# A change to a kernel

A Trainium2 kernel in Tile. Each change is traced through the code before it is run; then its result is given, and at the end why.

## The inputs

From the reference program:

~~~python
D_MODEL = 1024
BATCH = 1
SEQ = 256
DEPTH = 2
BRANCH_WIDTH = 512
N_BRANCHES = 3
SWA_Q_HEADS = 8
SWA_KV_HEADS = 2
SWA_GROUP = SWA_Q_HEADS // SWA_KV_HEADS
SWA_HEAD_DIM = BRANCH_WIDTH // SWA_Q_HEADS
WINDOW = 128
N_BUCKETS = 32
MAX_DISTANCE = 128
CONV_CHANNELS = BRANCH_WIDTH
CONV_WIDTH = 31
MLA_HEADS = 8
MLA_Q_RANK = 256
MLA_KV_RANK = 128
MLA_NOPE_DIM = 64
MLA_ROPE_DIM = 32
MLA_V_DIM = BRANCH_WIDTH // MLA_HEADS
ROPE_THETA = 10000.0
Q_BLOCK = 128
D_FF = 4 * D_MODEL
EPS = 1e-6
NEG_INF = -1e30
IN_SPLIT_SIZES = (
    SWA_Q_HEADS * SWA_HEAD_DIM,
    SWA_KV_HEADS * SWA_HEAD_DIM,
    SWA_KV_HEADS * SWA_HEAD_DIM,
    2 * CONV_CHANNELS,
    MLA_Q_RANK,
    MLA_KV_RANK,
    MLA_ROPE_DIM,
    N_BRANCHES * D_MODEL,
)
IN_COLS = sum(IN_SPLIT_SIZES)
IN_SPLIT_POINTS = tuple(sum(IN_SPLIT_SIZES[: i + 1]) for i in range(len(IN_SPLIT_SIZES) - 1))
GRID_W = 64
CTX_LEN = 256
RET_HEADS = 4
RET_DK = 128
RET_DV = 128
RET_CHUNK = 128
NA_HEADS = 8
def setup_inputs(seed=0):
    out = dict(first_inputs(seed))
    for name, value in second_inputs(seed + 1).items():
        if name != "x":
            out[name + "_2"] = value
    return out
def setup_inputs(seed=0):
    import zlib
    import numpy as np
    out = dict(_drawn_inputs(seed))
    spreads = {}
    factors = {'swa_sinks': 7.705,
     'g_q_norm': 8.0,
     'g_kv_norm': 4.817,
     'b_dw': 2.871,
     'b_conv_ln': 5.753,
     'ctx_2': 3.421,
     'b_mod_2': 5.042,
     'ab_log_decay_2': 28.64,
     'ab_rpb_2': 64.0,
     'pool_scale_2': 5.812,
     'moe_b_r1_2': 40.706,
     'moe_b_r2_2': 46.406}
    for name, (base, spread) in spreads.items():
        noise = np.random.default_rng([zlib.crc32(name.encode()), seed]).standard_normal(out[name].shape)
        drawn = base * np.exp(spread * noise) if base else spread * noise
        out[name] = jnp.asarray(drawn.astype(out[name].dtype))
    for name, factor in factors.items():
        out[name] = (out[name] * factor).astype(out[name].dtype)
    return out
~~~

## The kernel

This version passes the check below. Parts that the changes do not touch are left out, as marked.

~~~python
import math
from contextlib import ExitStack
import numpy as np
import concourse.bass as bass
import concourse.tile as tile
from concourse import mybir
F32 = mybir.dt.float32
F32R = mybir.dt.float32r
BF16 = mybir.dt.bfloat16
U32 = mybir.dt.uint32
I32 = mybir.dt.int32
AF = mybir.ActivationFunctionType
# ... lines 13 to 43 left out
def consts_k():
    return [("ident", np.eye(128)), ("ones", np.ones((128, 128)))]
# ... lines 46 to 144 left out
def host_b(i):
# ... lines 146 to 157 left out
    out["wr"] = np.ascontiguousarray(w.reshape(2, 8, 128, 40).transpose(2, 0, 1, 3)).reshape(128, -1)
# ... lines 159 to 185 left out
def host_a(i):
# ... lines 187 to 212 left out
    out["xT"] = np.ascontiguousarray(np.asarray(i["x"])[0].T.reshape(8, 128, 256).transpose(1, 0, 2))
# ... lines 214 to 232 left out
class K:
# ... lines 234 to 239 left out
    def pool(self, st, name, bufs=1, **kw):
        return st.enter_context(self.tc.tile_pool(name=name, bufs=bufs, reuse_waits="tile", **kw))
# ... lines 242 to 246 left out
    def split(self, raw):
        nc = self.nc
        hi = self.whp.tile([128, 2048], F32R, name="wh")
        nc.scalar.copy(hi, raw)
# ... lines 251 to 259 left out
        nc.tensor.matmul(ps, wh, xh, start=start, stop=False, skip_group_check=True)
        nc.tensor.matmul(ps, wh, xl, start=False, stop=False, skip_group_check=True)
        nc.tensor.matmul(ps, wl, xh, start=False, stop=stop, skip_group_check=True)
    def mmt(self):
        return self.pmm.tile([128, 2, 256], F32, name="mm")
    def smt(self):
        return self.psm.tile([128, 512], F32, name="sm")
# ... lines 267 to 277 left out
    def gproj(self, srcs, x, blocks=4, width=512, kh=4, banks=None, k0=0, last=True):
        nc = self.nc
        banks = banks or [self.mmt() for _ in range(blocks // 2)]
        for s, src in enumerate(srcs):
# ... lines 282 to 285 left out
            for lows in ((0, 1),) if final else ((0,), (1,)):
                for b in range(blocks):
                    for k in range(kh):
                        kk = s * kh + k
                        cs = slice(b * 128, b * 128 + 128)
                        ps = banks[b // 2][:, b % 2, :]
# ... lines 292 to 299 left out
        return banks
    def grows(self, srcs, x):
        nc = self.nc
        banks = [self.mmt().rearrange("p a b -> p (a b)") for _ in range(2)]
        for s, src in enumerate(srcs):
# ... lines 305 to 307 left out
            for b in range(2):
                tk = slice(b * 128, b * 128 + 128)
                for a, w in ((0, wh), (1, wh), (0, wl)):
                    for k in range(4):
                        kk = s * 4 + k
                        nc.tensor.matmul(banks[b], x(a, kk)[:, tk], w[:, k, :], start=(kk == 0 and a == 0 and w is wh),
                                         stop=(kk == 7 and w is wl), skip_group_check=True)
            yield
        return banks
# ... lines 317 to 319 left out
    def split_to(self, src, scale=None, hi=None, lo=None):
        nc = self.nc
        if scale is None:
            nc.scalar.copy(hi, src)
# ... lines 324 to 327 left out
    def rsqrt(self, y, v, w, iters=3):
        nc = self.nc
        a = self.sp.tile([128, w], F32, name=f"rsq{w}")
        nc.vector.tensor_single_scalar(a.bitcast(I32), v.bitcast(I32), 1, op=ALU.logical_shift_right)
        nc.vector.tensor_scalar(y.bitcast(I32), a.bitcast(I32), -1, 0x5F3759DF, op0=ALU.mult, op1=ALU.add)
        for _ in range(iters):
# ... lines 334 to 337 left out
    def s256(self, name, bufs=1):
        return self.sp.tile([128, 256], F32, name=name, bufs=bufs)
    def setup(self):
        nc, t = self.nc, self.t
        self.pmm = self.pool(self.ctx, "pmm", 3, space=PSUM)
        self.pmod = self.pool(self.ctx, "pmod", 1, space=PSUM)
        self.psm = self.pool(self.ctx, "psm", 3, space=PSUM)
        self.pmd = self.pool(self.ctx, "pmd", 1, space=PSUM)
        self.xT = self.cp.tile([128, 8, 256], F32, name="xT")
        for h in range(2):
            nc.sync.dma_start(self.xT[:, 4 * h:4 * h + 4, :], t["xT"][:, 4 * h:4 * h + 4, :])
        ck = self.const(self.cp, consts_k(), "ck", "cK")
        self.ident, self.ones = ck("ident"), ck("ones")
    def open_ab(self):
        st = self.sab = ExitStack()
        self.wp = self.pool(st, "wp", 4)
        self.whp = self.pool(st, "whp", 2)
        self.wlp = self.pool(st, "wlp", 2)
        self.hp = self.pool(st, "hp", 1)
        self.sp = self.pool(st, "sp", 1)
        self.ptp = self.pool(st, "ptp", 3)
    def open_a(self):
        nc, t = self.nc, self.t
        self.sy = ExitStack()
        self.py = self.pool(self.sy, "py", 4, side="right")
        st = self.sa = ExitStack()
        self.pa = self.pool(st, "pa", 1, side="right")
# ... lines 365 to 370 left out
    def a4(self, name, tag, bufs, shape=(128, 4, 256), dt=F32):
# ... lines 372 to 375 left out
        return self.py.tile([128, 4, 256], F32R, name=name, tag="y")
# ... lines 377 to 403 left out
    def t5_bias(self):
        nc, t = self.nc, self.t
        st = ExitStack()
        tp = self.pool(st, "t5", 1, side="right")
# ... lines 408 to 448 left out
        for j in range(6):
            oh = tp.tile([128, 4, 512], BF16, name="oh", bufs=2)
            nc.vector.tensor_scalar(oh, rep[:, :, j * 512:(j + 1) * 512], rel[:, 8:9], None, op0=ALU.is_equal)
            ps = self.smt()
# ... lines 453 to 457 left out
            nc.scalar.copy(ev, ps)
            nc.gpsimd.dma_start(d2[:, :, j * 512:(j + 1) * 512], ev)
        st.close()
# ... lines 461 to 469 left out
    def rms_in(self, gname, l):
# ... lines 471 to 473 left out
        for k in range(8):
            gc = g[:, l * 8 + k:l * 8 + k + 1]
            hi, lo = x(0, k), x(1, k)
            nc.scalar.mul(hi, self.xT[:, k, :], gc)
            nc.vector.scalar_tensor_tensor(lo, self.xT[:, k, :], gc, hi.bitcast(F32), op0=ALU.mult, op1=ALU.subtract)
# ... lines 479 to 487 left out
    def rms_stat(self, r, squares):
        nc = self.nc
        ps = self.smt()
# ... lines 491 to 495 left out
    def square_sum(self, out, part, squares):
        nc = self.nc
        for h in range(4):
            sq = squares((128, 2, 256))
            nc.scalar.activation(sq, self.xT[:, 2 * h:2 * h + 2, :], AF.Square)
# ... lines 501 to 505 left out
        nc.scalar.copy(strips, part)
# ... lines 507 to 509 left out
    def layer_a(self, l):
# ... lines 511 to 517 left out
        first = self.split_ins
# ... lines 519 to 521 left out
        if l == 0:
            self.open_a()
            t5 = self.t5_bias()
            with self.tc.issue_after(first):
                next(t5)
        C, P = self.C, self.P
        rb = self.b2(rinv)
        ua, ug = self.ring("ua"), self.ring("ug")
        for banks, dst in zip(bu, (ua, ug)):
            for b, ps in enumerate(banks):
                mul(dst[:, 2 * b:2 * b + 2, :], ps, rb)
# ... lines 533 to 536 left out
        banks = self.proj([win[l, 2, h] for h in range(2)], xg)
        kT, vT = self.a4("kT", "kT", 1, (128, 256)), self.mp((128, 256))
        mul(kT, banks[0][:, 0, :], rinv)
        mul(vT, banks[0][:, 1, :], rinv)
        ps = self.smt()
        vr = self.sp.tile([128, 2, 128], F32, name="vr")
        for b in range(2):
            nc.tensor.transpose(ps[:, b * 128:(b + 1) * 128], vT[:, b * 128:(b + 1) * 128], self.ident)
        nc.vector.tensor_copy(vr.rearrange("p a b -> p (a b)"), ps[:, 0:256])
        cc = self.ring("cc", (128, 3, 256))
        mul(cc[:, 2, :], banks[1][:, 0, :], rinv)
# ... lines 548 to 550 left out
        mul(kt[64:128, 0, :], banks[1][0:64, 1, :], kr[0:64, :])
        mul(kt[64:128, 1, :], banks[1][64:128, 1, :], kr[64:128, :])
        nc.vector.tensor_add(kf[0][64:128, 0, :], kt[64:128, 0, :], kt[64:128, 1, :])
        ps = self.proj([t["wcq"][l]], xg, blocks=2, width=256, kh=8)[0]
        mul(cc[:, 0:2, :], ps, rb)
# ... lines 556 to 559 left out
        banks = self.proj([win[l, 3, h] for h in range(2)], xg)
        qT = self.a4("qT", "qT", 1)
        for b, ps in enumerate(banks):
            mul(qT[:, 2 * b:2 * b + 2, :], ps, rb)
        if l == 0:
# ... lines 565 to 567 left out
            nc.gpsimd.dma_start(self.wr.rearrange("p l k c -> p (l k c)"), t["wr"])
# ... lines 569 to 573 left out
        def gate(i):
            banks = yield from self.gproj([win[l, 4 + i, h] for h in range(2)], xg)
            g = self.a4("gate", *(("z", 2) if i < 2 else ("gate", 3)))
            for b, ps in enumerate(banks):
                mul(g[:, 2 * b:2 * b + 2, :], ps, rb)
# ... lines 579 to 585 left out
        def branch(n):
            y = ys[n]
            for c in range(2):
                banks = self.proj([t["wbr"][l, 2 * n + c]], lambda part, k: y[part][:, k, :])
                g = gates[2 * n + c]
                for b, ps in enumerate(banks):
# ... lines 592 to 608 left out
        for _ in branch(2):
            pass
        self.through(gate(3))
        for _ in branch(1):
            pass
        for _ in mods:
# ... lines 615 to 619 left out
        for c in range(2):
            banks = self.proj([t["wout"][l, c, h] for h in range(2)], zx)
            for b, ps in enumerate(banks):
                sl = slice(4 * c + 2 * b, 4 * c + 2 * b + 2)
                nc.vector.tensor_add(self.xT[:, sl, :], self.xT[:, sl, :], ps)
        self.dump(f"xm{l}", self.xT)
# ... lines 626 to 631 left out
        self.dump(f"xl{l}", self.xT)
# ... lines 633 to 635 left out
        live = set(range(len(gens)))
# ... lines 637 to 644 left out
    def attend(self, qk, nkeys, scale, bias, sink, pv):
        nc = self.nc
        per = 512 // nkeys
        sm8 = lambda n: self.sp.tile([128, 8], F32, name=n, bufs=2)
        mx, nm, den, rd, es = sm8("mx"), sm8("nm"), sm8("den"), sm8("rd"), sm8("es")
        for g in range(2):
# ... lines 651 to 653 left out
            for hh in range(0, 4, per):
                ps = self.smt()
# ... lines 656 to 665 left out
            nc.vector.tensor_scalar(nm[:, hs], mx[:, hs], -1.0, None, op0=ALU.mult)
            yield
            for i in range(4):
                nc.scalar.activation(pt[:, i, :], pt[:, i, :], AF.Exp, bias=nm[:, h0 + i:h0 + i + 1],
# ... lines 670 to 675 left out
            for kt in range(nkeys // 128):
                ps = self.smt()
                for i in range(4):
                    nc.tensor.transpose(ps[:, i * 128:(i + 1) * 128], pt[:, i, kt * 128:(kt + 1) * 128], self.ident)
                sb = self.ptp.tile([128, 4, 128], F32, name="PT")
                nc.scalar.copy(sb.rearrange("p a b -> p (a b)"), ps)
# ... lines 682 to 685 left out
    def swa(self, l, qT, kT, vr):
# ... lines 687 to 689 left out
        for blk in range(2):
# ... lines 691 to 696 left out
            def pv(g, sbs):
                for kt, sb in enumerate(sbs):
# ... lines 699 to 706 left out
    def mla_norm(self, l, cc):
# ... lines 708 to 710 left out
        ps = self.smt()
# ... lines 712 to 724 left out
    def mla_prep(self, l, cc):
# ... lines 726 to 732 left out
        for hp in range(4):
            pk = self.smt()
            nc.tensor.matmul(pk[:, 0:256], wkv[:, hp * 128:(hp + 1) * 128], cc[:, 2, :], start=True, stop=True)
            for i in range(2):
                h = hp * 2 + i
                nc.scalar.copy(kf[h // 4][0:64, h % 4, :], pk[i * 64:(i + 1) * 64, 0:256])
# ... lines 739 to 742 left out
        for b in range(2):
            pv = self.smt()
            nc.tensor.matmul(pv, cc[:, 2, b * 128:(b + 1) * 128], wkv[:, 512:1024], start=True, stop=True)
            nc.scalar.copy(vr[:, b, :], pv)
        qf = self.qf = [self.a4("qf0", "qf", 2), self.a4("qf1", "qf", 2)]
        for hp in range(4):
            pq = self.smt()
# ... lines 750 to 755 left out
    def mla(self, l):
# ... lines 757 to 759 left out
        for blk in range(2):
# ... lines 761 to 765 left out
            def pv(g, sbs):
                for i in range(4):
                    h = 4 * g + i
                    for kt, sb in enumerate(sbs):
# ... lines 770 to 791 left out
    def conv_tail(self, l, acc):
        nc, P = self.nc, self.P
        ps = self.smt()
        for c in range(4):
            nc.tensor.matmul(ps[:, 0:256], self.ones, acc[:, c, :], start=(c == 0), stop=(c == 3))
        mu = self.s256("mr")
        nc.vector.tensor_scalar(mu, ps[:, 0:256], 1.0 / 512, None, op0=ALU.mult)
        nc.vector.tensor_sub(acc, acc, self.b2(mu, 4))
        sq = self.ring("csq")
        nc.scalar.activation(sq, acc, AF.Square)
        ps = self.smt()
# ... lines 803 to 817 left out
    def mlp(self, l, side):
# ... lines 819 to 821 left out
        acc = [self.smt() for _ in range(3)] + [self.pmd.tile([128, 512], F32, name="md")]
        def up(g):
            banks = self.proj([t["wup"][l, g, h] for h in range(2)], xg)
            hh, hl = self.ytile("hh"), self.ytile("hl")
            for b, ps in enumerate(banks):
# ... lines 827 to 830 left out
                nc.scalar.copy(hh[:, sl, :], r)
# ... lines 832 to 852 left out
        for g in range(1, 8):
# ... lines 854 to 856 left out
            if g == 1:
                ps = self.pmod.tile([128, 2, 256], F32, name="mod")
# ... lines 859 to 864 left out
        for b in range(4):
# ... lines 866 to 868 left out
            nc.vector.tensor_add(self.xT[:, sl, :], self.xT[:, sl, :], tmp)
    def mod_setup(self):
        nc = self.nc
        cv = self.PB("cvec")
        sg = self.sp.tile([128, 16], F32, name="csg")
        nc.scalar.activation(sg, cv, AF.Tanh, scale=0.5)
        nc.vector.scalar_tensor_tensor(sg, sg, 1.0, cv, op0=ALU.add, op1=ALU.mult)
        sc = self.cp.tile([128, 8, 32], F32, name="sc32")
# ... lines 877 to 880 left out
    def mods(self, i):
        nc = self.nc
        w = self.t["wmod"][i].rearrange("(p k) c -> p k c", k=8)
        for g in range(3):
            ps = self.pmod.tile([128, 512], F32, name="mod")
# ... lines 886 to 891 left out
            rows = self.mp((128, 512))
            nc.scalar.copy(rows, ps)
            pt = self.pmod.tile([128, 512], F32, name="mod")
            for j in range(4):
                nc.tensor.matmul(pt[:, j * 8:(j + 1) * 8], rows[:, j * 128:(j + 1) * 128], self.PB("modsel"), start=True,
# ... lines 897 to 907 left out
    def open_b(self):
        st = self.sbx = ExitStack()
        self.pb = self.pool(st, "pb", 1, side="right")
        self.pbn = self.pool(st, "pbn", 1, side="right")
# ... lines 912 to 920 left out
    def decay_tables(self):
        nc = self.nc
        lg = self.lg = self.pb.tile([128, 8], F32, name="lg")
        s8 = lambda n: self.sp.tile([128, 8], F32, name=n)
# ... lines 925 to 963 left out
    def modulated(self, src, sh, sc, hi, lo):
        nc = self.nc
        for k in range(8):
            tmp = self.mp((128, 256))
            nc.vector.tensor_scalar(tmp, src(k), sc[:, k:k + 1], sh[:, k:k + 1], op0=ALU.mult, op1=ALU.add)
            nc.scalar.copy(hi(k), tmp)
# ... lines 970 to 976 left out
    def ctx_part(self):
        nc, t, x = self.nc, self.t, self.cxm
        src = lambda c: [t["wab"][c, h] for h in range(2)]
        kc, vc, kd = (self.n4(n, (128, 2, 512)) for n in ("kc", "vc", "kd"))
        for b, ps in enumerate(self.rows_proj(src(0), x)):
            nc.vector.tensor_copy(kc[:, b, :], ps)
        for b, ps in enumerate(self.rows_proj(src(1), x)):
            nc.vector.tensor_copy(vc[:, b, :], ps)
        wd = self.sp.tile([128, 2, 2, 4], F32, name="cdec")
        lgv = self.lg.rearrange("p (d h) -> p d h", d=2)
        for d in range(2):
            for b in range(2):
                nc.vector.tensor_scalar(wd[:, d, b, :], lgv[:, d, :], self.CB("cpos")[:, 2 * d + b:2 * d + b + 1], None,
                                        op0=ALU.mult)
        nc.scalar.activation(wd, wd, AF.Exp)
        self.St = self.pb.tile([128, 2, 4, 128], F32, name="St")
        for d in range(2):
            nc.vector.tensor_mul(kd.rearrange("p b (h e) -> p (b h) e", h=4), kc.rearrange("p b (h e) -> p (b h) e", h=4),
                                 wd[:, d].rearrange("p b h -> p (b h)")[:, :, None].to_broadcast([128, 8, 128]))
            ps = self.smt()
            for h in range(4):
                for b in range(2):
                    nc.tensor.matmul(ps[:, h * 128:(h + 1) * 128], kd[:, b, h * 128:(h + 1) * 128],
                                     vc[:, b, h * 128:(h + 1) * 128], start=(b == 0), stop=(b == 1),
                                     skip_group_check=True)
            nc.scalar.copy(self.St[:, d].rearrange("p h e -> p (h e)"), ps)
        self.nkc = self.pbn.tile([128, 4, 256], F32, name="nkc")
        for b, ps in enumerate(self.proj(src(2), x)):
            nc.vector.tensor_copy(self.nkc[:, 2 * b:2 * b + 2, :], ps)
        self.nvc = self.pbn.tile([128, 2, 512], F32, name="nvc")
        for b, ps in enumerate(self.rows_proj(src(3), x)):
            nc.vector.tensor_copy(self.nvc[:, b, :], ps)
    def rope_x(self, banks, dst, tab):
        nc = self.nc
        c, s = self.CB(tab + "c"), self.CB(tab + "s")
        for b, ps in enumerate(banks):
            o = dst[:, 2 * b:2 * b + 2, :]
            tmp = self.mp()
            nc.vector.tensor_mul(o, ps, self.b2(c))
            nc.vector.tensor_mul(tmp[0:64], ps[64:128], self.b2(s)[64:128])
            nc.vector.tensor_mul(tmp[64:128], ps[0:64], self.b2(s)[0:64])
            nc.vector.tensor_add(o, o, tmp)
    def mixer(self):
        nc, t = self.nc, self.t
        m = self.mc[0]
        x = self.xhalves()
        self.modulated(lambda k: self.xT[:, k, :], m[:, 0:8], m[:, 8:16], lambda k: x(0, k), lambda k: x(1, k))
        nc.vector.tensor_scalar(self.xT, self.xT, ALPHA, None, op0=ALU.mult)
        src = lambda c: [t["wab"][c, h] for h in range(2)]
        nqT = self.n4("nqT")
        for b, ps in enumerate(self.proj(src(6), x)):
            nc.vector.tensor_copy(nqT[:, 2 * b:2 * b + 2, :], ps)
        nkT = self.n4("nkT")
        for b, ps in enumerate(self.proj(src(2), x)):
            nc.vector.tensor_copy(nkT[:, 2 * b:2 * b + 2, :], ps)
        nv = self.n4("nv", (128, 2, 512))
        for b, ps in enumerate(self.rows_proj(src(3), x)):
            nc.vector.tensor_copy(nv[:, b, :], ps)
        out, args = {}, []
        def g_na():
            out["na"] = yield from self.na(nqT, nkT, nv)
        def g_ret():
            rq, rk = self.n4("rq"), self.n4("rk")
            rv, rg = self.n4("rv", (128, 2, 512)), self.n4("rg", (128, 2, 512))
            self.rope_x((yield from self.gproj(src(4), x)), rq, "q")
            self.rope_x((yield from self.gproj(src(0), x)), rk, "k")
            for b, ps in enumerate((yield from self.grows(src(1), x))):
                nc.vector.tensor_copy(rv[:, b, :], ps)
            for b, ps in enumerate((yield from self.grows(src(5), x))):
                tg = self.mp((128, 512))
                nc.scalar.activation(tg, ps, AF.Tanh, scale=0.5)
                nc.vector.scalar_tensor_tensor(rg[:, b, :], tg, 1.0, ps, op0=ALU.add, op1=ALU.mult)
            args.extend((rq, rk, rv, rg))
        def g_prep():
            yield
            for l in range(2):
                self.route_prep(l)
                yield
        self.weave([(g_na(), 16), (g_ret(), NAW), (g_prep(), 3), (iter(()), 1)])
        out["ret"] = self.through(self.retention(*args))
        for c in range(2):
            banks = None
            for s, key in ((1, "na"), (0, "ret")):
# ... lines 1060 to 1069 stand in the diff
        self.aff, self.mod1, self.mod2, self.rc = {}, {}, {}, {}
        for i, j, m, o in ((0, 0, 0, 24), (0, 1, 1, 0), (1, 0, 1, 24)):
            c = (i * 2 + j) * 8
            gs, bs = g[:, c:c + 8], b[:, c:c + 8]
            sh, sc = self.mc[m][:, o:o + 8], self.mc[m][:, o + 8:o + 16]
            t = self.cp.tile([128, 2, 8], F32, name=f"aff{i}{j}")
            nc.vector.tensor_scalar(t[:, 0, :], gs, ALPHA, None, op0=ALU.mult)
            nc.vector.tensor_scalar(t[:, 1, :], bs, ALPHA, None, op0=ALU.mult)
            self.aff[i, j] = t
            t = (self.cp if j else self.sp).tile([128, 2, 8], F32, name=f"mod{i}{j}")
            nc.vector.tensor_mul(t[:, 0, :], gs, sc)
            nc.vector.tensor_mul(t[:, 1, :], bs, sc)
            nc.vector.tensor_add(t[:, 1, :], t[:, 1, :], sh)
            self.mod1[i, j] = t
    def route_prep(self, l):
        nc = self.nc
        ab, W = self.mod1[l, 0], self.wr[:, l]
        ps = self.smt()
        for k in range(8):
            nc.tensor.matmul(ps[:, 40:80], ab[:, 1, k:k + 1].to_broadcast([128, 128]), W[:, k, :], start=(k == 0), stop=(k == 7))
        rc = self.rc[l] = self.cp.tile([128, 2, 40], F32, name=f"rc{l}")
        nc.vector.tensor_add(rc[:, 1], ps[:, 40:80], self.PB("br")[:, l * 40:(l + 1) * 40])
        nc.vector.tensor_mul(W, W, ab[:, 0, :, None].to_broadcast([128, 8, 40]))
        ps = self.smt()
        for k in range(8):
            nc.tensor.matmul(ps[:, 0:40], self.ones, W[:, k, :], start=(k == 0), stop=(k == 7))
        nc.vector.tensor_copy(rc[:, 0], ps[:, 0:40])
        ps = self.smt()
        nc.tensor.transpose(ps[0:16, 0:128], ab.rearrange("p a k -> p (a k)"), self.ident)
        r = self.mp((128, 128))[0:16]
        nc.vector.tensor_copy(r, ps[0:16, 0:128])
        d = self.t["scr_mod"][l]
# ... lines 1102 to 1123 stand in the diff
        V.tensor_scalar(v, mv[:, :, 1], 1e-5, None, op0=ALU.add)
        self.rsqrt(r, v, 2)
        V.scalar_tensor_tensor(nm, mv[:, :, 0], -1.0, r, op0=ALU.mult, op1=ALU.mult)
        return banks, mv[:, :, 0], r, nm
    def spread(self, ps, cols):
        for b in range(2):
            self.nc.tensor.matmul(ps[:, b * 128:(b + 1) * 128], cols[:, b:b + 1].to_broadcast([128, 128]), self.ident,
                                  start=True, stop=True)
        return self.b2(ps)
    def state(self, i, j, mu, r, ps, order=(0, 1, 2, 3)):
        nc, ha, a = self.nc, self.xT, self.aff[i, j]
        mu, r = self.spread(ps[:, 0, :], mu), self.spread(ps[:, 1, :], r)
        for h in order:
            sl = slice(2 * h, 2 * h + 2)
            nc.vector.tensor_sub(ha[:, sl, :], ha[:, sl, :], mu)
            nc.vector.tensor_mul(ha[:, sl, :], ha[:, sl, :], r)
            for k in (2 * h, 2 * h + 1):
                nc.scalar.activation(ha[:, k, :], ha[:, k, :], AF.Identity, bias=a[:, 1, k:k + 1], scale=a[:, 0, k:k + 1])
# ... lines 1142 to 1148 stand in the diff
                cs = slice(c * 512, (c + 1) * 512)
                V.scalar_tensor_tensor(o[:, c], banks[b][c], mu[:, b:b + 1], self.gb[:, 0, cs], op0=ALU.subtract, op1=ALU.mult)
                V.scalar_tensor_tensor(o[:, c], o[:, c], r[:, b:b + 1], self.gb[:, 1, cs], op0=ALU.mult, op1=ALU.add)
                nc.sync.dma_start(out[b * 128:(b + 1) * 128, cs], o[:, c])
    def na(self, nqT, nkT, nv):
        nc = self.nc
        yh, yl = self.ytile("nah"), self.ytile("nal")
        s8 = lambda n: self.sp.tile([128, 8], F32, name=n, bufs=2)
        stat = [[s8(n) for n in ("den", "mx", "nm", "rd")] for _ in range(2)]
        Ps, yps = {}, {}
        def front(u):
            blk, h = u // 8, u % 8
            den, mx, nm, rd = stat[blk]
            pr = slice((h % 2) * 64, (h % 2) * 64 + 64)
            hc = slice(h, h + 1)
            q = nqT[pr, h // 2, blk * 128:(blk + 1) * 128]
            ps = self.smt()
            nc.tensor.matmul(ps[:, 0:256], q, nkT[pr, h // 2, :], start=True, stop=True)
            nc.tensor.matmul(ps[:, 256:512], q, self.nkc[pr, h // 2, :], start=True, stop=True)
            P = Ps[u] = self.ptp.tile([128, 512], F32, name="nP", tag="PT")
            nc.vector.scalar_tensor_tensor(P[:, 0:256], ps[:, 0:256], 0.125, self.nb[:, blk, h, :], op0=ALU.mult, op1=ALU.add)
            nc.vector.tensor_scalar(P[:, 256:512], ps[:, 256:512], 0.125, None, op0=ALU.mult)
            nc.vector.tensor_reduce(mx[:, hc], P, axis=AX.X, op=ALU.max)
            nc.vector.tensor_scalar(nm[:, hc], mx[:, hc], -1.0, None, op0=ALU.mult)
            nc.scalar.activation(P, P, AF.Exp, bias=nm[:, hc], accum_out=den[:, hc])
            nc.vector.reciprocal(rd[:, hc], den[:, hc])
            nc.vector.tensor_scalar(P, P, rd[:, hc], None, op0=ALU.mult)
        def back(u):
            blk, h = u // 8, u % 8
            pr = slice((h % 2) * 64, (h % 2) * 64 + 64)
            if h == 0:
                yps[blk] = self.pmd.tile([128, 4, 128], F32, name="md")
            P = Ps.pop(u)
            pt = self.smt()
            for kt in range(4):
                nc.tensor.transpose(pt[:, kt * 128:(kt + 1) * 128], P[:, kt * 128:(kt + 1) * 128], self.ident)
            sb = self.pbn.tile([128, 4, 128], F32, name="nPT", bufs=2)
            nc.scalar.copy(sb.rearrange("p a b -> p (a b)"), pt)
            for kt in range(4):
                v = nv[:, kt, h * 64:(h + 1) * 64] if kt < 2 else self.nvc[:, kt - 2, h * 64:(h + 1) * 64]
                nc.tensor.matmul(yps[blk][pr, h // 2, :], v, sb[:, kt, :], start=(kt == 0), stop=(kt == 3),
                                 skip_group_check=True)
            if h == 7:
                sl = slice(blk * 128, (blk + 1) * 128)
                self.split_to(yps[blk], hi=yh[:, :, sl], lo=yl[:, :, sl])
        front(0)
        front(1)
        for u in range(16):
            yield
            if u < 14:
                front(u + 2)
            back(u)
        return yh, yl
    def retention(self, rq, rk, rv, rg):
        nc, CB = self.nc, self.CB
        o = self.n4("oret", (128, 2, 512))
        w = self.s256("mr")
        st = w[:, 0:48].rearrange("p (b h k) -> p b h k", b=2, h=4)
        mv = w[:, 48:64].rearrange("p (b h k) -> p b h k", b=2, h=4)
        va, r = w[:, 64:72], w[:, 72:80]
        ops = [self.pmod.tile([128, 512], F32, name="mod"), self.pmd.tile([128, 512], F32, name="md")]
        parts = {}
        def front(h):
            att, qd = self.mp(), self.pb.tile([128, 2, 256], F32, name="qd", bufs=2)
            ps = self.smt().rearrange("p (a b) -> p a b", a=2)
            for j in range(2):
                nc.tensor.matmul(ps[:, j, :], rk[:, h, j * 128:(j + 1) * 128], rq[:, h, :], start=True, stop=True)
            nc.vector.tensor_mul(att, ps, self.MT[:, h])
            for d in range(2):
                nc.scalar.activation(qd[:, d, :], CB("qpos")[:, d * 256:(d + 1) * 256], AF.Exp,
                                     scale=self.lg[:, d * 4 + h:d * 4 + h + 1])
            nc.vector.tensor_mul(qd, qd, self.b2(rq[:, h, :]))
            parts[h] = att, qd
        def back(h):
            att, qd = parts.pop(h)
            for b in range(2):
                tk = slice(b * 128, (b + 1) * 128)
                out = ops[b][:, h * 128:(h + 1) * 128]
                for j in range(2):
                    nc.tensor.matmul(out, att[:, j, tk], rv[:, j, h * 128:(h + 1) * 128], start=(j == 0), stop=False,
                                     skip_group_check=True)
                for d in range(2):
                    nc.tensor.matmul(out, qd[:, d, tk], self.St[:, d, h, :], start=False, stop=(d == 1),
                                     skip_group_check=True)
        front(0)
        for h in range(4):
            yield
            if h < 3:
                front(h + 1)
            back(h)
            for b in range(2):
                hs = slice(h * 128, (h + 1) * 128)
                nc.vector.bn_stats(st[:, b, h, :], ops[b][:, hs])
                nc.vector.bn_aggr(mv[:, b, h, :], st[:, b, h, :])
                nc.vector.scalar_tensor_tensor(o[:, b, hs], ops[b][:, hs], mv[:, b, h, 0:1], rg[:, b, hs], op0=ALU.subtract,
                                               op1=ALU.mult)
        nc.vector.tensor_scalar(va.rearrange("p (b h) -> p b h", b=2), mv[:, :, :, 1], 1e-5, None, op0=ALU.add)
        self.rsqrt(r, va, 8)
        yield
        yh, yl = self.ytile("rth"), self.ytile("rtl")
        for b in range(2):
            o4 = o[:, b].rearrange("p (h e) -> p h e", h=4)
            nc.vector.tensor_mul(o4, o4, r[:, 4 * b:4 * b + 4, None].to_broadcast([128, 4, 128]))
            ps = self.smt().rearrange("p (a b) -> p a b", a=4)
            for h in range(4):
                nc.tensor.transpose(ps[:, h, :], o[:, b, h * 128:(h + 1) * 128], self.ident)
            sl = slice(b * 128, (b + 1) * 128)
            self.split_to(ps, 0.5, hi=yh[:, :, sl], lo=yl[:, :, sl])
        return yh, yl
    def pool_prep(self):
        nc, t = self.nc, self.t
        self.plw = self.pc.tile([128, 4, 2, 256], F32, name="plw")
        nc.gpsimd.dma_start(self.plw.rearrange("p g k c -> p (g k c)"), t["poolw"])
        self.band = self.pc.tile([128, 4, 2, 136], F32, name="band")
        nc.gpsimd.dma_start(self.band.rearrange("p g b c -> p (g b c)"), t["cP"])
        for g in range(4):
            for k in range(2):
                kk = 2 * g + k
                nc.gpsimd.tensor_scalar(self.plw[:, g, k, :], self.plw[:, g, k, :], self.mod1[0, 1][:, 0, kk:kk + 1], None,
                                        op0=ALU.mult)
        self.pls2 = self.sp.tile([128, 8], F32, name="pls2")
        nc.vector.tensor_mul(self.pls2, self.PB("psc"), self.mc[1][:, 16:24])
    def pool_mixer(self):
        nc, ha = self.nc, self.xT
        V = nc.vector
        banks, mu, r, nm = self.rows()
        xr = self.trp.tile([128, 2, 1024], F32, name="xr", tag="tr")
        for c in (1, 0):
            cs = slice(c * 512, (c + 1) * 512)
            nc.scalar.activation(xr[:, 0, cs], banks[0][c], AF.Identity, bias=nm[:, 0:1], scale=r[:, 0:1])
            V.tensor_scalar(xr[:, 1, cs], banks[1][c], mu[:, 1:2], r[:, 1:2], op0=ALU.subtract, op1=ALU.mult)
        self.state(0, 1, mu, r, self.pmd.tile([128, 2, 256], F32, name="md"), (3, 2, 1, 0))
        zs = {}
        def window(g):
            ps = self.smt().rearrange("p (a b) -> p a b", a=2)
            for k in range(2):
                kk = 2 * g + k
                for b in range(2):
                    nc.tensor.matmul(ps[:, k, b * 120:b * 120 + 136], xr[:, b, kk * 128:(kk + 1) * 128], self.band[:, g, b, :],
                                     start=(k + b == 0), stop=(b == 1), skip_group_check=True)
            zs[g] = self.hdp.tile([128, 2, 256], F32, name="plz", tag="hT" if g % 2 else "hd")
            nc.scalar.copy(zs[g], ps)
        def mix(g):
            ps = self.smt().rearrange("p (a b) -> p a b", a=2)
            for e in range(2):
                for k in range(2):
                    nc.tensor.matmul(ps[:, e, :], self.plw[:, g, k, e * 128:(e + 1) * 128], zs[g][:, k, :], start=(k == 0),
                                     stop=(k == 1))
            for e in range(2):
                kk = 2 * g + e
                V.scalar_tensor_tensor(ha[:, kk, :], ps[:, e, :], self.pls2[:, kk:kk + 1], ha[:, kk, :], op0=ALU.mult,
                                       op1=ALU.add)
        window(3)
        window(2)
        mix(3)
        window(1)
        mix(2)
# ... lines 1306 to 1312 stand in the diff
        flat = lambda ps: ps.rearrange("p a b -> p (a b)")
# ... lines 1314 to 1326 stand in the diff
            nc.tensor.transpose(psl[:, b * 40:b * 40 + 40], lT[:, b * 128:(b + 1) * 128], self.ident[0:40, 0:40])
        rc, lgt, nr = self.rc[l], sm("lgt", 40), sm("nr", 40)
        for b in range(2):
            V.tensor_scalar(nr[:, b], rc[:, 0], nm[:, b:b + 1], None, op0=ALU.mult)
            V.tensor_add(nr[:, b], nr[:, b], rc[:, 1])
# ... lines 1332 to 1338 stand in the diff
                                     scale=r[:, b:b + 1])
        def top(x, n, name):
            m8, i8, ix = sm(name + "m", 8), sm(name + "i", 8, U32), sm(name + "x", n)
            for b in range(2):
                V.max(m8[:, b], x[:, b])
                V.max_index(i8[:, b], m8[:, b], x[:, b])
            V.tensor_copy(ix, i8[:, :, 0:n])
            return m8, ix
        gm, gi = top(lgt[:, :, 0:8], 1, "g")
        off, le = sm("off", 4), sm("le", 32)
        for b in range(2):
            V.tensor_scalar(off[:, b], iota[:, 0:4], gi[:, b], -1.0e38, op0=ALU.not_equal, op1=ALU.mult)
        for b in range(2):
            V.tensor_tensor(le[:, b].rearrange("p (g e) -> p g e", g=4), lgt[:, b, 8:40].rearrange("p (g e) -> p g e", g=4),
                            off[:, b, :, None].to_broadcast([128, 4, 8]), op=ALU.add)
        em, ei = top(le, 2, "e")
        A, o2 = sm("selA", 32, BF16), sm("o2", 32)
        for b in range(2):
            V.tensor_scalar(o2[:, b], iota[:, 0:32], ei[:, b, 1:2], None, op0=ALU.is_equal)
        for b in range(2):
            V.scalar_tensor_tensor(A[:, b], iota[:, 0:32], ei[:, b, 0:1], o2[:, b], op0=ALU.is_equal, op1=ALU.add)
        ps = self.smt()
        nc.tensor.matmul(ps[:, 0:64], self.trib, A.rearrange("p b e -> p (b e)"), start=True, stop=False, skip_group_check=True)
        nc.tensor.matmul(ps[:, 32:64], self.oneb, A[:, 0], start=False, stop=True, skip_group_check=True)
        pos = sm("pos", 32)
        V.tensor_scalar(pos, A, -1.0, 1000.0, op0=ALU.add, op1=ALU.mult)
        V.tensor_add(pos, pos, ps[:, 0:64].rearrange("p (b e) -> p b e", b=2))
        dms = [None] * 16
        def dispatch(p):
            d = self.dmp.tile([128, 2, 2, 64], F32, name="Dm")
            V.tensor_tensor(d, CC("iota")[:, None, None, 0:64].to_broadcast([128, 2, 2, 64]),
                            pos[:, :, 2 * p:2 * p + 2, None].to_broadcast([128, 2, 2, 64]), op=ALU.is_equal)
            dms[p] = d.rearrange("p b e s -> p b (e s)")
        xsel, sct, wsl = [None] * 16, [None] * 16, [None] * 16
        def gather(p):
            dispatch(p)
            xsel[p] = self.xsp.tile([128, 8, 128], F32, name="xs")
        def gather_half(p, h):
            ps = self.pmod.tile([128, 4, 128], F32, name="mod") if h else self.mmt().rearrange("p a b -> p (a b)").rearrange(
                "p (k s) -> p k s", k=4)
            for k in range(4):
                kk = h * 4 + k
                for b in range(2):
                    nc.tensor.matmul(ps[:, k, :], tr[:, b, kk * 128:(kk + 1) * 128], dms[p][:, b], start=(b == 0),
                                     stop=(b == 1))
            ab = self.mod2[l]
            for k in range(4):
                kk = h * 4 + k
                if k % 2:
                    nc.scalar.activation(xsel[p][:, kk, :], ps[:, k, :], AF.Identity, bias=ab[:, 1, kk:kk + 1],
                                         scale=ab[:, 0, kk:kk + 1])
                else:
                    V.tensor_scalar(xsel[p][:, kk, :], ps[:, k, :], ab[:, 0, kk:kk + 1], ab[:, 1, kk:kk + 1], op0=ALU.mult,
                                    op1=ALU.add)
        def scatter(p):
            d = dms[p]
            ps = self.pmod.tile([128, 2, 256], F32, name="mod")
            for b in range(2):
                nc.tensor.transpose(ps[:, 0, b * 128:(b + 1) * 128], d[:, b], self.ident)
            for b in range(2):
                nc.tensor.matmul(ps[:, 1, 0:2], d[:, b], comb[:, b, 2 * p:2 * p + 2], start=(b == 0), stop=(b == 1),
                                 skip_group_check=True)
            s = self.scp.tile([128, 256], F32R, name="sct")
            w = self.scp.tile([128, 1], F32, name="wsl")
            V.tensor_copy(s, ps[:, 0, :])
            V.tensor_copy(w[0:64], ps[0:64, 1, 0:1])
            V.tensor_copy(w[64:128], ps[64:128, 1, 1:2])
            sct[p], wsl[p] = s, w
        wts = self.wts
        late = []
        def gateup(p):
            x = xsel[p]
            outs = []
            for j in range(2):
                ps = flat(self.mmt())
                for k in range(8):
                    for e in range(2):
                        mm = nc.tensor.matmul(ps[e * 64:(e + 1) * 64, :], x[:, k, e * 64:(e + 1) * 64],
                                         wts[l, p][j][e][k // 4][:, (k % 4) * 512:(k % 4 + 1) * 512], start=(k == 0),
                                         stop=(k == 7), skip_group_check=True)
# ... lines 1419 to 1439 left out
        V.tensor_reduce(gs, ge, axis=AX.X, op=ALU.add)
# ... lines 1441 to 1443 left out
        V.tensor_scalar(w1, w2, 1.0, None, op0=ALU.add)
# ... lines 1445 to 1453 left out
        self.state(l, 0, mu, r, self.pmod.tile([128, 2, 256], F32, name="mod"))
        ps = self.smt()
# ... lines 1456 to 1458 left out
        V.scalar_tensor_tensor(ov, pos, 63.5, comb, op0=ALU.is_ge, op1=ALU.mult)
        cnt = self.sp.tile([128, 1], F32, name="cnt")
        V.tensor_reduce(cnt, ps[:, 0:32], axis=AX.X, op=ALU.max)
        cnti = self.sp.tile([128, 1], I32, name="cnti")
        V.tensor_copy(cnti, cnt)
        cnts = self.cnts = self.sp.tile([128, 32], I32, name="cnts")
        V.tensor_copy(cnts, ps[:, 0:32])
        acc = [self.smt() for _ in range(3)] + [self.pmd.tile([128, 512], F32, name="md")]
        acc = [a.rearrange("p (a b) -> p a b", a=2) for a in acc]
        def down(p, hd):
            ps = flat(self.mmt())
            for k in range(4):
                mm = nc.tensor.transpose(ps[:, k * 128:(k + 1) * 128], hd[:, k * 128:(k + 1) * 128], self.ident)
            hT = self.hdp.tile([128, 4, 128], F32, name="hT")
            nc.scalar.copy(hT.rearrange("p a b -> p (a b)"), ps)
# ... lines 1474 to 1476 left out
            for half in range(2):
                ps = flat(self.mmt())
# ... lines 1479 to 1523 left out
        for k in range(8):
            V.scalar_tensor_tensor(self.xT[:, k, :], acc[k // 2][:, k % 2, :], m[:, 40 + k:41 + k], self.xT[:, k, :],
                                   op0=ALU.mult, op1=ALU.add)
    def load(self, n=1):
        t, nc = self.t, self.nc
        for _ in range(n):
# ... lines 1530 to 1540 left out
            for i, (e, h) in enumerate(((0, 0), (1, 0), (0, 1), (1, 1)) if cols else ((0, 0), (0, 1), (1, 0), (1, 1))):
# ... lines 1542 to 1548 left out
    def open_mw(self):
        st = self.smw = ExitStack()
        self.mwp = self.pool(st, "mwp", 1, side="right")
        self.wts, self.nload = {}, 0
        self.mws = [self.mwp.tile([128, 2048], F32, name="mw", tag=f"mw{i}") for i in range(12)]
    def open_c(self):
        st = self.sc = ExitStack()
        pc = self.pc = self.pool(st, "pc")
# ... lines 1557 to 1560 left out
        self.xsp = self.pool(st, "xsp", 2)
        self.trp = self.pool(st, "trp", 1)
        self.dmp = self.pool(st, "dmp", 3)
        self.scp = self.pool(st, "scp", 3)
        self.hdp = self.pool(st, "hdp", 1)
        self.yp = self.pool(st, "yp", 2)
        self.sp = self.pool(st, "sp3", 1)
# ... lines 1568 to 1572 left out
    def overflow(self, l, ov, cnts, tr):
        nc, t, tc = self.nc, self.t, self.tc
        V = nc.vector
        m = self.mc[l]
        flat = lambda ps: ps.rearrange("p a b -> p (a b)")
        ps = flat(self.mmt())
        for b in range(2):
            nc.tensor.transpose(ps[0:32, b * 128:(b + 1) * 128], ov[:, b, :], self.ident)
# ... lines 1581 to 1586 left out
        for k in range(8):
            ps = self.mmt()
            for b in range(2):
                nc.tensor.transpose(ps[:, 0, b * 128:(b + 1) * 128], tr[:, b, k * 128:(k + 1) * 128], self.ident)
            V.tensor_scalar(tT[:, k, :], ps[:, 0, :], ab[:, 0, k:k + 1], ab[:, 1, k:k + 1], op0=ALU.mult, op1=ALU.add)
        with tc.For_i(0, 32, 1) as i:
# ... lines 1593 to 1595 left out
            with tc.If(rv > 64):
                row = self.yp.tile([128, 256], F32, name="ovr", tag="yh")
                nc.sync.dma_start(row, t["scr_ov"][bass.ds(i, 1), :].broadcast_to([128, 256]))
                hid = [self.yp.tile([128, 2, 256], F32, name="ohd", tag="yl") for _ in range(2)]
                for c in range(4):
                    pg = self.mmt()
                    for j, src in enumerate((t["wg"], t["wu"])):
# ... lines 1603 to 1615 left out
                for d in range(4):
                    ps = self.mmt()
# ... lines 1618 to 1624 left out
                    for k in range(2):
                        dd = d * 2 + k
                        V.scalar_tensor_tensor(self.xT[:, dd, :], ps[:, k, :], m[:, 40 + dd:41 + dd], self.xT[:, dd, :],
                                               op0=ALU.mult, op1=ALU.add)
    def params(self):
        nc, t = self.nc, self.t
        self.cp = self.pool(self.ctx, "const")
        po, pw = offsets(PA_W)
        pa = self.cp.tile([128, pw], F32, name="ppa")
        nc.scalar.dma_start(pa, t["pA"])
        bo, bw = offsets(PB_W)
        pb = self.cp.tile([128, bw], F32, name="ppb")
# ... lines 1637 to 1639 left out
        self.mc = [self.cp.tile([128, 48], F32, name="mc0"), self.cp.tile([128, 48], F32, name="mc1")]
        self.mctx = self.cp.tile([128, 16], F32, name="mctx")
        self.wr = self.cp.tile([128, 2, 8, 40], F32, name="wr")
    def run(self, out):
# ... lines 1644 to 1650 left out
        for k in range(8):
            nc.vector.scalar_tensor_tensor(self.xT[:, k, :], self.xT[:, k, :], self.P("gfin")[:, k:k + 1], r,
                                           op0=ALU.mult, op1=ALU.mult)
        self.dump("xf", self.xT)
# ... lines 1655 to 1661 left out
        self.moe(0)
        self.pool_mixer()
        self.moe(1, (1, 0))
# ... lines 1665 to 1687 left out
~~~

## The check

Each version is built for the chip and then run in the instruction-level simulator with its race detector on. The run must end, and the outputs must be finite and agree with the reference within bounds. A version can fail by a data race, a semaphore race, a deadlock, NaN or inf, wrong values, a read of memory that it has not written, or a refusal by the build. The simulator fills memory that was never written with NaN and refuses most reads of bytes that still belong to an earlier tile. Tile gives a tile its slot at its first write; tiles of one tag take their slots in the order in which the code first writes them, while other ready work may be reordered; a deadlock over slots is found when the kernel is built. The race detector takes semaphore waits and drains, with what follows from them, as order. Queue order serves between TensorE's matmuls and transposes, except in the row-tile case below; on another engine it does not order a compute instruction's write after an earlier compute instruction's read, whatever the distance. It also counts as data races, when nothing orders them, two engines on one PSUM bank and 32-partition quadrant, reads included; two matmuls from different row tiles of one tiling mode into one bank and quadrant; and two Pool instructions in which different Q7 cores both read or both write the same 16 partitions, the cores being counted from each operand's start partition. A wait on an engine's compute instruction covers its earlier compute instructions. Most reads of SBUF or PSUM bytes last written under another tensor's name are refused, padding included.

## Change 1, to the kernel above

~~~diff
--- before.py
+++ after.py
@@ -1060,10 +1060,15 @@
                 y = out[key]
                 banks = self.proj([t["wabo"][c, s]], lambda part, k: y[part][:, k, :], banks=banks, k0=4 * (1 - s),
                                   last=(s == 0))
+                if (c, s) == (1, 1):
+                    self.rows_half(0, True, [self.smt() for _ in range(2)])
+                    self.router_half(0, 0, True)
             for b in range(4):
                 kk = c * 4 + b
                 nc.vector.scalar_tensor_tensor(self.xT[:, kk, :], banks[b // 2][:, b % 2, :], m[:, 16 + kk:17 + kk],
                                                self.xT[:, kk, :], op0=ALU.mult, op1=ALU.add)
+        self.rows_half(1, False, self.flat_banks(1))
+        self.router_half(0, 1, False)
     def affines(self):
         nc = self.nc
         g, b = self.PB("lng"), self.PB("lnb")
@@ -1102,22 +1107,33 @@
         nc.gpsimd.dma_start(d, r)
         t = self.mod2[l] = self.cp.tile([128, 2, 8], F32, name=f"mod2{l}")
         nc.gpsimd.dma_start(t, d.rearrange("(a u) v -> a (u v)", a=2).rearrange("a (p k) -> p a k", k=8))
-    def rows(self, halves=(0, 1)):
+    def rows_half(self, c, first, banks):
+        nc = self.nc
+        if first:
+            self.rb = [[None, None], [None, None]]
+            self.bnst = self.cp.tile([128, 2, 2, 6], F32, name="bnst")
+        for b, ps in enumerate(banks):
+            for k in range(4):
+                nc.tensor.transpose(ps[:, k * 128:(k + 1) * 128], self.xT[:, c * 4 + k, b * 128:(b + 1) * 128], self.ident)
+            nc.vector.bn_stats(self.bnst[:, b, c, :], ps)
+            self.rb[b][c] = ps
+    def router_half(self, l, c, first):
+        if first:
+            self.psl = self.smt()
+        for k in range(4 * c, 4 * c + 4):
+            self.nc.tensor.matmul(self.psl[0:40, 0:256], self.wr[:, l, k, :], self.xT[:, k, :],
+                                  start=(first and k == 4 * c), stop=(not first and k == 4 * c + 3))
+    def flat_banks(self, n):
+        if n == 0:
+            return [self.mmt().rearrange("p a b -> p (a b)") for _ in range(2)]
+        return [self.mmt().rearrange("p a b -> p (a b)"), self.pmod.tile([128, 512], F32, name="mod")]
+    def rows(self, halves=()):
         nc = self.nc
         V = nc.vector
-        banks = [[None, None], [None, None]]
-        st = self.sp.tile([128, 2, 2, 6], F32, name="bnst")
+        for n, c in enumerate(halves):
+            self.rows_half(c, n == 0, self.flat_banks(n))
+        banks, st = self.rb, self.bnst
         mv = self.sp.tile([128, 2, 2], F32, name="bnmv")
-        for n, c in enumerate(halves):
-            for b in range(2):
-                if n + b < 2:
-                    ps = self.mmt().rearrange("p a b -> p (a b)")
-                else:
-                    ps = self.pmod.tile([128, 512], F32, name="mod")
-                for k in range(4):
-                    nc.tensor.transpose(ps[:, k * 128:(k + 1) * 128], self.xT[:, c * 4 + k, b * 128:(b + 1) * 128], self.ident)
-                V.bn_stats(st[:, b, c, :], ps)
-                banks[b][c] = ps
         for b in range(2):
             V.bn_aggr(mv[:, b, :], st[:, b])
         v, r, nm = (self.sp.tile([128, 2], F32, name=x) for x in ("rowv", "rowr", "rown"))
@@ -1142,7 +1158,7 @@
     def final(self, out):
         nc = self.nc
         V = nc.vector
-        banks, mu, r, _ = self.rows()
+        banks, mu, r, _ = self.rows((0, 1))
         for b in range(2):
             o = self.xsp.tile([128, 2, 512], F32, name="fin", tag="xs")
             for c in range(2):
@@ -1306,7 +1322,7 @@
         window(0)
         mix(1)
         mix(0)
-    def moe(self, l, halves=(0, 1)):
+    def moe(self, l, halves=()):
         nc, t, CC, tc = self.nc, self.t, self.CC, self.tc
         V = nc.vector
         m = self.mc[l]
@@ -1314,13 +1330,10 @@
         sm = lambda name, n, dt=F32: self.sp.tile([128, 2, n], dt, name=name)
         bc = lambda a, n: a.to_broadcast([128, 2, n])
         iota = CC("iota")
-        psl = self.smt()
         for n, c in enumerate(halves):
-            for k in range(4 * c, 4 * c + 4):
-                nc.tensor.matmul(psl[0:40, 0:256], self.wr[:, l, k, :], self.xT[:, k, :], start=(k == 4 * halves[0]),
-                                 stop=(k == 4 * halves[1] + 3))
+            self.router_half(l, c, n == 0)
         lT = self.sp.tile([40, 256], F32, name="lT")
-        nc.scalar.copy(lT, psl[0:40, 0:256])
+        nc.scalar.copy(lT, self.psl[0:40, 0:256])
         banks, mu, r, nm = self.rows(halves)
         psl = self.smt()
         for b in range(2):
@@ -1332,7 +1345,7 @@
         for b in range(2):
             V.scalar_tensor_tensor(lgt[:, b], psl[:, b * 40:b * 40 + 40], r[:, b:b + 1], nr[:, b], op0=ALU.mult, op1=ALU.add)
         tr = self.trp.tile([128, 2, 1024], F32, name="tr")
-        for c in halves:
+        for c in range(2):
             for b in range(2):
                 nc.scalar.activation(tr[:, b].rearrange("p (k a) -> p k a", k=8)[:, :, c * 64:(c + 1) * 64],
                                      banks[b][c].rearrange("p (a k) -> p k a", k=8), AF.Identity, bias=nm[:, b:b + 1],
~~~

### Trace

1. Hunks, in order.
 - `mixer`, in the `c` loop: at `(c, s) == (1, 1)` it takes two `smt` banks for `rows_half(0, True, ...)` and one more `smt` for `router_half(0, 0, True)`. After the loop it adds `rows_half(1, False, self.flat_banks(1))` (one `mmt`, one `pmod`) and `router_half(0, 1, False)`.
 - `rows` is split. The banks move to `self.rb`, the statistics to `self.bnst` in `cp`, and the default `halves` goes from `(0, 1)` to `()`.
 - `final` now passes `(0, 1)`.
 - `moe`: the default `halves` becomes `()`, the router product goes through `router_half` into `self.psl`, and the `tr` loop runs over `range(2)`.

2. PSUM at the mixer's new calls. The pools are `pmm` 3, `pmod` 1, `psm` 3 and `pmd` 1, one bank each, eight in all. At `(1, 1)` the `c = 1` projection holds two `mmt` banks. `rows_half(0)` takes two `smt` and `self.psl` takes the third, so psm is full. `retention` released its `smt` tiles through `split_to`, and its `pmod`/`pmd` tiles through `bn_stats` and the subtract-multiply. The rest of the `c = 1` loop uses no `smt` in its printed lines. `flat_banks(1)` takes one `mmt` and the `pmod` slot. The mixer itself has enough banks.

3. Does half 0 read final data? The transposes read `self.xT[:, 0..3, ...]`. The `c = 0` pass wrote blocks `kk = 0..3` with `scalar_tensor_tensor` before `c = 1` began, and Tile orders the reads behind those writes. Half 1 reads blocks 4..7 after the `c = 1` adds. The data are right.

4. Is the split router group sound? For `c = 0, first = True`, `start` is true at `k = 0` only. For `c = 1, first = False`, `stop` is true at `k = 7`. The group stays open over other TensorE work, but `self.psl` owns its whole bank, so no other `start` clears its written-bits. `self.wr[:, 0]` was scaled by `route_prep(0)` inside the weave, before this point. The accumulation holds.

5. New names. `self.bnst` is a `cp` tile of 2*2*6*4 = 96 bytes per partition. All four slices `[:, b, c, :]` are written by `bn_stats`, two per half, before `bn_aggr` in `moe(0)`. Both operands are legal: VectorE reads PSUM and writes SBUF. On `moe(0)`'s call, `rows(())` picks up `self.rb` and `self.bnst` as just filled.

6. The callers of `rows` under the new default, in run order:
 - `moe(0)` calls `rows(())` after the mixer filled `rb`.
 - `pool_mixer` has the line `banks, mu, r, nm = self.rows()`, which no hunk touches.
 - `moe(1, (1, 0))` passes halves.
 - `final` passes `(0, 1)`.

 What does `pool_mixer` get? With `halves = ()` the loop over `enumerate(halves)` makes no trip, so no transposes and no `bn_stats` run there. `banks, st = self.rb, self.bnst` then returns the tiles from the mixer. Does anything refill them in between? `rb` is assigned only in `rows_half`, a new method whose only callers are the two mixer lines and `rows`; the diff adds none near the end of `moe`. The tiles are stale: they hold `xT` from before `moe(0)`.

7. What follows for slot lifetimes? In `pool_mixer`, `xr` is written by `nc.scalar.activation(xr[:, 0, cs], banks[0][c], ...)` and `V.tensor_scalar(xr[:, 1, cs], banks[1][c], ...)`. These become the last accessors of the four mixer banks. A tile's release depends on all its accessors, so these stay held until the `xr` instructions:
 - `rb[0][0]` and `rb[1][0]`: two of three `psm` slots.
 - `rb[0][1]`: one of three `pmm` slots.
 - `rb[1][1]`: the only `pmod` slot.

8. Can `moe(0)` run under that? `gather_half(p, 1)` does `ps = self.pmod.tile([128, 4, 128], F32, name="mod")`, with name, and so tag, `"mod"`, in a one-slot pool. Its first matmul must wait for the release of `rb[1][1]`, which is the `V.tensor_scalar` into `xr[:, 1, 512:1024]`.

 Could that instruction run early? Its scalars `mu` and `r` come from the stale `bnst`, so no data dependence on `moe(0)`'s result stops it. But its output `xr` is `self.trp.tile(..., name="xr", tag="tr")`, and `trp` has `bufs = 1`. The slot belongs to `moe(0)`'s `tr` until all readers of `tr` are done. Those readers include `nc.tensor.matmul(ps[:, k, :], tr[:, b, kk * 128:(kk + 1) * 128], dms[p][:, b], ...)` with `kk = h * 4 + k`, that is, `gather_half(p, 1)` itself for `kk = 4..7`.

 The cycle is: the gather's `pmod` tile waits on the release of `rb[1][1]`; that waits on the write of `xr`; that waits on the release of `tr`; that waits on the gather. No reordering breaks it.

9. Is there a second cycle, should the first be discounted? `acc = [self.smt() for _ in range(3)] + ...` needs all three `psm` slots at once, while `rb[0][0]` and `rb[1][0]` are held until `xr`. `scatter` and `self.state(l, 0, mu, r, self.pmod.tile(...))` also want the single `pmod` slot, and the `mod` tiles are first written in code order. These waits all end at `xr` as well. The lines that call `gather_half` are left out, but `xsel` is filled nowhere else printed, and `gateup` reads all eight `k` of it.

10. If the slots did not block, what would the run give? `xr` would be built from the pre-`moe(0)` rows while `self.state(0, 1, mu, r, ...)` normalised the new `xT` with old means: finite and wrong. That lies behind the build-time cycle. A read of released bytes is less likely, since the release is computed from every accessor, the late one included.

11. Remaining places. `moe(1, (1, 0))` runs `router_half(1, 1, True)` with `start` at `k = 4`, then `router_half(1, 0, False)` with `stop` at `k = 3`: correct. `rows((1, 0))` takes two `mmt`, then `mmt` plus `pmod`, the old bank pattern. In `moe(0)` itself, the local `psl = self.smt()` can take the slot of `self.psl` after the `lT` copy. The `tr` loop over `range(2)` covers both halves in either order. Nothing fails here.

12. Weighing. The early halves for `moe(0)` are sound in themselves. The changed default also reaches `pool_mixer`, which keeps the mixer's four banks alive across `moe(0)`, and the one `pmod` slot and the one `tr` slot then wait on each other on every schedule. The forecast is a deadlock over slots, found at the build; wrong values would come second.

Verdict before the run: it deadlocks (chance of passing: 3 in 100).

### Result

The version deadlocked.

~~~text
DeadlockException: Deadlock detected!
Tile bnmv_14331 (needed by I-14332, InstBNStatsAggregate from kernel.py::1138) is waiting for a slot of tag 'bnmv' (without tag= or offset=, a tile's tag is its name) of pool 'sp3' (bufs=1); all of that tag's slots are held by bnmv_11396.
Tile Dm_11925 (needed by I-11926, InstTensorTensor from kernel.py::1382) is waiting for a slot of tag 'Dm' (without tag= or offset=, a tile's tag is its name) of pool 'dmp' (bufs=3); all of that tag's slots are held by Dm_11466, Dm_11607, Dm_11766.
Tile mod_11482 (needed by I-11483, InstMatmult from kernel.py::1395) is waiting for a slot of tag 'mod' (without tag= or offset=, a tile's tag is its name) of pool 'pmod' (bufs=1); all of that tag's slots are held by mod_11302.
If the tiles on a line above must be live at the same time, raise bufs= for their tag or give some of them another tag.
  line 1697, in kernel: with tile.TileContext(nc) as tc:
~~~

## Trying a fix

Steps 6 to 8 found it: mod_11302 is `rb[1][1]`, which blocks mod_11482 in `gather_half`; the Dm line is gathers stalled behind it. bnmv_14331, waiting on bnmv_11396, closes another link. `pool_mixer` must transpose the current `xT` into fresh banks, so its call needs both halves.

~~~diff
--- before.py
+++ after.py
@@ -1288,5 +1288,5 @@
         nc, ha = self.nc, self.xT
         V = nc.vector
-        banks, mu, r, nm = self.rows()
+        banks, mu, r, nm = self.rows((0, 1))
         xr = self.trp.tile([128, 2, 1024], F32, name="xr", tag="tr")
         for c in (1, 0):
~~~

With both halves named, `pool_mixer` again fills three `mmt` banks and one `pmod` bank from the new `xT`, and the mixer's four banks end at the `tr` activations of `moe(0)`. `bnst` has one slot in `cp`, free again after each `bn_aggr`. The remaining risk is that `psm` is full from the mixer until the `lT` copy, which matters only if a left-out line takes an `smt` bank; the failed build had already reached the gathers. Chance of passing: 90 in 100.

The patched version passed the check.

The run confirms that fresh banks in `pool_mixer` end the deadlock; it does not prove which tile `mod_11302` was, an identity that rests partly on left-out lines, and the patched version was not run on a chip. The patch cures the fault and gives up nothing of the change: the early halves for `moe(0)` stay. The default of `rows` is still `halves=()`, so a later bare call elsewhere would again return stored tiles.

## Why change 1 failed

The deciding rules are Tile's: a tile's release depends on all its accessors, and tiles of one tag are first written in code order. Before the change the default `(0, 1)` made the unchanged call in `pool_mixer` transpose and measure `xT` anew, so its `xr` instructions read banks of their own and held none through `moe(0)`.

On a chip. The build stops while the instructions are being ordered, so no program exists and nothing reaches a chip.

The trace in hindsight. Step 6 decided it, by checking the one caller that no hunk touched; step 8 followed it to the `pmod` slot the message names. One detail of step 2 is false, without effect on the forecast: only the last two `smt` tiles of `retention` are released through `split_to`, and the four of its `front` are released by `nc.vector.tensor_mul(att, ps, self.MT[:, h])`. Step 8 closes its cycle through the one `tr` slot, a real wait, but misses the `bnmv` slot that the message reports: `bn_aggr` in `pool_mixer` is blocked before `xr` is reached, because `moe(0)`'s `mu` is still to be read by `self.state(l, 0, mu, r, ...)`, whose `pmod` tile comes, likely, after the gather's. Step 9 notes that the calls of `gather_half` are left out; `mod_11482`, first needed by a matmul, fits that function. The stale values of step 10 and the held `psm` banks of step 9 were not run on their own; the patched version has neither in `pool_mixer`, which transposes and measures anew.

To carry over. When a default argument changes so that a helper returns stored tiles instead of computing them, check every caller that no hunk touches: a stale reader lengthens the tiles' lives and can hold a one-slot pool shut.
